# A change to a kernel

A Trainium2 kernel in raw Bass. Each change is traced through the code before it is run; then its result is given, and at the end why.

## The inputs

From the reference program:

~~~python
D_MODEL = 1024
BATCH = 1
SEQ = 128
DEPTH = 2
DEC_BATCH = 1
DEC_SEQ = 512
PAST_LEN = 128
GRID_W = 64
HEAD_DIM = 64
N_RET_HEADS = 8
N_NA_HEADS = 8
RET_WIDTH = N_RET_HEADS * HEAD_DIM
NA_WIDTH = N_NA_HEADS * HEAD_DIM
MIX_WIDTH = RET_WIDTH + NA_WIDTH
IN_WIDTH = 4 * RET_WIDTH + 3 * NA_WIDTH
D_FF = 2816
CONV_W = 3
CHUNK = 128
NA_KH_MAX = 8
NA_KW = 16
NA_QB = 16
NA_KB = 2 * NA_KW
ATTN_QBLOCK = 128
ROPE_BASE = 10000.0
EPS = 1e-6
NEG_INF = -1e9
kernel_name = "hymba_retention_natten_prefix_dit"
_drawn_inputs = setup_inputs
def setup_inputs(seed: int = 0) -> dict:
    key = jax.random.key(seed)
    ks = jax.random.split(key, 24)
    f32 = jnp.float32
    def nrm(k, shape, scale):
        return scale * jax.random.normal(k, shape, f32)
    decay_base = jnp.log(jnp.power(2.0, 5.0 + jnp.arange(N_RET_HEADS, dtype=f32)) - 1.0)
    return {
        'x_prompt': nrm(ks[0], (BATCH, SEQ, D_MODEL), 1.0),
        'x_sample': nrm(ks[1], (DEC_BATCH, DEC_SEQ, D_MODEL), 1.0),
        'c': nrm(ks[2], (DEC_BATCH, D_MODEL), 1.0),
        'cache_na_k': nrm(ks[3], (DEC_BATCH, DEPTH, PAST_LEN, N_NA_HEADS, HEAD_DIM), 1.0),
        'cache_na_v': nrm(ks[4], (DEC_BATCH, DEPTH, PAST_LEN, N_NA_HEADS, HEAD_DIM), 1.0),
        'state_ret_fwd': nrm(ks[5], (DEC_BATCH, DEPTH, N_RET_HEADS, HEAD_DIM, HEAD_DIM), 0.5),
        'state_ret_bwd': nrm(ks[6], (DEC_BATCH, DEPTH, N_RET_HEADS, HEAD_DIM, HEAD_DIM), 0.5),
        'c_ctx': nrm(ks[7], (D_MODEL,), 1.0),
        'ada_w': nrm(ks[8], (DEPTH, D_MODEL, 6 * D_MODEL), 0.5 * D_MODEL ** -0.5),
        'ada_b': nrm(ks[9], (DEPTH, 6 * D_MODEL), 0.02),
        'g_pre_mix': 1.0 + nrm(ks[10], (DEPTH, D_MODEL), 0.05),
        'g_post_mix': 1.0 + nrm(ks[11], (DEPTH, D_MODEL), 0.05),
        'g_pre_ffn': 1.0 + nrm(ks[12], (DEPTH, D_MODEL), 0.05),
        'g_post_ffn': 1.0 + nrm(ks[13], (DEPTH, D_MODEL), 0.05),
        'w_in': nrm(ks[14], (DEPTH, D_MODEL, IN_WIDTH), D_MODEL ** -0.5),
        'ret_decay_fwd': decay_base + nrm(ks[15], (DEPTH, N_RET_HEADS), 0.1),
        'ret_decay_bwd': decay_base + nrm(ks[16], (DEPTH, N_RET_HEADS), 0.1),
        'na_rpb': nrm(ks[17], (DEPTH, N_NA_HEADS, 2 * NA_KH_MAX - 1, 2 * NA_KW - 1), 0.5),
        'w_out': nrm(ks[18], (DEPTH, MIX_WIDTH, D_MODEL), MIX_WIDTH ** -0.5),
        'w_up': nrm(ks[19], (DEPTH, D_MODEL, 2 * D_FF), D_MODEL ** -0.5),
        'conv_w': nrm(ks[20], (DEPTH, CONV_W, 2 * D_FF), CONV_W ** -0.5),
        'conv_b': nrm(ks[21], (DEPTH, 2 * D_FF), 0.02),
        'w_down': nrm(ks[22], (DEPTH, D_FF, D_MODEL), D_FF ** -0.5),
    }
def setup_inputs(seed=0):
    import zlib
    import numpy as np
    out = dict(_drawn_inputs(seed))
    spreads = {}
    factors = {'state_ret_fwd': 8.0, 'state_ret_bwd': 8.0, 'conv_b': 5.187}
    for name, (base, spread) in spreads.items():
        noise = np.random.default_rng([zlib.crc32(name.encode()), seed]).standard_normal(out[name].shape)
        drawn = base * np.exp(spread * noise) if base else spread * noise
        out[name] = jnp.asarray(drawn.astype(out[name].dtype))
    for name, factor in factors.items():
        out[name] = (out[name] * factor).astype(out[name].dtype)
    return out
~~~

## The kernel

This version passes the check below. Parts that the changes do not touch are left out, as marked.

~~~python
from contextlib import ExitStack
import numpy as np
import concourse.bass as bass
from concourse import mybir
F32 = mybir.dt.float32
F32R = mybir.dt.float32r
F16 = mybir.dt.float16
ACT = mybir.ActivationFunctionType
ALU = mybir.AluOpType
AX = mybir.AxisListType
P = 128
D = 1024
DEPTH = 2
CTX = 128
LAT = 512
TOK = CTX + LAT
NT = TOK // P
# ... lines 18 to 20 left out
DH = 64
H = 8
HP = H // 2
F = 2816
KD = D // P
KF = F // P
W = 512
NB_IN = 7
W_IN_COL = [0, 1, 2, 3, 6, 4, 5]
EPS = 1e-6
NEG = -1e9
BIG = 3.0e38
SCALE = DH ** -0.5
CB = 16
NQB = GRID_W // CB
DIST = 7 * P
SLOTS = 4
ADA = 6 * KD
ADA_FIRST = 2 * KD
G_IN = NB_IN * 4
# ... lines 41 to 45 left out
BIAS_ROUND = 12
GS = ADA + GW
ROUNDS = GS // SLOTS
# ... lines 49 to 51 left out
LEAD_ROUNDS = ADA_FIRST // SLOTS
S_OUT0 = NB_IN * 8
S_UP0 = S_OUT0 + G_OUT + 4
S_DOWN0 = S_UP0 + G_UP
S_HALF = (G_DOWN + ADA_FIRST) // 2
assert GS % SLOTS == 0 and GW % SLOTS == 0 and S_HALF % SLOTS == 0 and S_DOWN0 + 2 * S_HALF == GS
assert S_UP0 % SLOTS == 0 and W_UP0 % SLOTS == 0 and ADA_FIRST + 4 * NB_IN + 4 == ADA
# ... lines 59 to 65 stand in the diff
def stream_ada(col):
    if col < ADA_FIRST:
# ... lines 68 to 74 stand in the diff
NBIAS = 5
def key_blocks(jb):
# ... lines 77 to 83 left out
def build(nc, t):
    with ExitStack() as ctx:
        def sem(name):
            return ctx.enter_context(nc.semaphore(name))
        def sb(name, shape, dt=F32, stack=ctx):
            return stack.enter_context(nc.sbuf_tensor(name, shape, dt))
        x = sb("x", [P, NT, D])
# ... lines 91 to 93 left out
        ident = sb("ident", [P, P])
        rope = sb("rope", [P, 2, NT - 1, DH])
        dist = sb("dist", [P, DIST], F16)
        qpos = sb("qpos", [P, 2, LAT], F16)
        kpos = sb("kpos", [P, 2])
        masks = sb("masks", [P, NBIAS, CB])
        cond = sb("cond", [P, 2, D])
        ada_sq = sb("ada_sq", [P, D])
        par = sb("par", [P, NPAR])
        mod = sb("mod", [P, ADA, 2])
        gain = sb("gain", [P, KD, 2])
# ... lines 105 to 108 left out
        lgp = sb("lgp", [P, 2, HP])
        kdec = sb("kdec", [P, 2, H])
        st0 = sb("st0", [P, 2, HP, DH])
        ctx_kT = sb("ctx_kT", [P, HP, P])
# ... lines 113 to 127 left out
        aT_hi = sb("aT_hi", [P, KD, TOK], F32R)
        with ExitStack() as s:
            y_ffn = sb("y_ffn", [P, NT, W], F32, s)
            zt_ffn = sb("zt_ffn", [P, D], F32, s)
        aT_lo = sb("aT_lo", [P, KD, TOK], F32R)
        with ExitStack() as s:
            qT = sb("qT", [P, HP, TOK], F32, s)
# ... lines 135 to 138 left out
            kT = sb("kT", [P, HP, TOK], F32, s)
            vt = sb("vt", [P, NT, H, DH], F32, s)
            sg = sb("sg", [P, NT, W], F32, s)
# ... lines 142 to 151 left out
            with ExitStack() as s2:
# ... lines 153 to 155 left out
                with ExitStack() as s3:
                    oT = sb("oT", [P, HP, TOK], F32, s3)
# ... lines 158 to 161 left out
        with ExitStack() as s:
# ... lines 163 to 165 left out
            zt = sb("zt", [P, D], F32, s)
            gb_mix = sb("gb_mix", [P, 2, D], F32, s)
            sq_mix = sb("sq_mix", [P, D], F32, s)
        with ExitStack() as s:
            m = sb("m", [P, KF, TOK], F32, s)
            cv = sb("cv", [P, 4, TOK], F32, s)
            gb_ffn = sb("gb_ffn", [P, 2, D], F32, s)
            sq_ffn = sb("sq_ffn", [P, W], F32, s)
        bank = [ctx.enter_context(nc.psum_tensor(f"bank{i}", [P, 512], F32)) for i in range(8)]
        CTX_BANK = (4, 7)
        PER, PRIME, LEAD = {}, {}, {}
        def counted(name, per, prime=0, lead=0):
# ... lines 178 to 183 stand in the diff
        raw_full = [counted(f"raw_full{i}", 16 * ROUNDS, 0, 16 * LEAD_ROUNDS) for i in range(SLOTS)]
        raw_free = [counted(f"raw_free{i}", ROUNDS, 1, LEAD_ROUNDS) for i in range(SLOTS)]
        ada_part = counted("ada_part", ADA, 0, ADA_FIRST)
# ... lines 187 to 192 left out
        mod_done = counted("mod_done", 5)
# ... lines 194 to 200 left out
        norm_tp = counted("norm_tp", 2 * KD)
        norm_mod = counted("norm_mod", 2 * KD)
        norm_hi = counted("norm_hi", 2 * KD)
        norm_lo = counted("norm_lo", 2 * KD)
        in_done = counted("in_done", NB_IN * (NT - 1))
# ... lines 206 to 209 left out
        qk_T = counted("qk_T", 4 * NT)
# ... lines 211 to 216 left out
        qf_exp = counted("qf_exp", HP)
        qf_done = counted("qf_done", HP)
# ... lines 219 to 221 left out
        ret_oT = counted("ret_oT", HP + 1)
# ... lines 223 to 233 left out
        mix_lo = counted("mix_lo", 2 * NT)
# ... lines 235 to 245 left out
        gb_done = counted("gb_done", 8)
# ... lines 247 to 261 left out
        primed = sem("primed")
# ... lines 263 to 267 left out
        def at(s_, layer, n):
            return layer * PER[s_] + (n + PRIME[s_] + LEAD[s_])
        def full(s, layer):
            return raw_full[s % SLOTS], at(raw_full[s % SLOTS], layer, 16 * (s // SLOTS + 1))
        def freed(s, layer):
            return raw_free[s % SLOTS], at(raw_free[s % SLOTS], layer, s // SLOTS + 1)
# ... lines 274 to 282 left out
        def qk_bank(b, tt):
# ... lines 284 to 299 stand in the diff
                    rnd = r if layer is None else sp_.snap(layer * ROUNDS + r + LEAD_ROUNDS)
                    for s in range(SLOTS):
# ... lines 302 to 308 stand in the diff
                                 (dec[:, 0, :], t["dec_f"][lay].to_broadcast([P, H])),
                                 (dec[:, 1, :], t["dec_b"][lay].to_broadcast([P, H])),
# ... lines 311 to 313 left out
                    sp_.dma_start(dst, src).then_inc(par_in, 16)
                stream(layer, 0, BIAS_ROUND)
                sp_.dma_start(bias_raw[:], t["bias"][lay].rearrange("o p n -> p (o n)")).then_inc(bias_in, 16)
                sp_.wait_ge(st_done, at(st_done, layer, 1))
                sp_.dma_start(t["st"][lay].rearrange("o p n -> (o p) n"), stt[:]).then_inc(kv_out, 16)
                sp_.wait_ge(in_copied, at(in_copied, layer, 3 * NT))
                sp_.dma_start(t["nv"][lay].rearrange("o p n -> (o p) n"), vn[:, 0, :]).then_inc(kv_out, 16)
                sp_.dma_start(vt[:, 0, :, 0:DH], vn[:, 0, :].rearrange("p (h d) -> p h d", h=H)).then_inc(v_moved, 16)
                for r in range(ROWS):
                    tt, p0 = 1 + r // 2, GRID_W * (r % 2)
                    for jb in range(NQB):
# ... lines 325 to 334 stand in the diff
                sp_.dma_start(dst, x[:, tt, :]).then_inc(y_out, 16)
            sp_.wait_ge(y_out, 16 * NT)
            sp_.wait_ge(kv_out, 16 * 3 * DEPTH)
        @block.gpsimd
        def _(pool):
            for n, (s_, k) in enumerate((s_, k) for s_, k in PRIME.items() if k):
                pool.memset(prime[:, n:n + 1], 0.0).then_inc(s_, k)
            pool.memset(eps[:], EPS).then_inc(primed, 1)
            with pool.Fori(0, DEPTH) as layer:
                pool.wait_ge(bias_in, at(bias_in, layer, 16))
                for e_, part in enumerate([1, 0, 1, 2, 1]):
                    pool.tensor_tensor(
                        bias[:, :, e_, :].rearrange("p h (r c) -> p h r c", c=CB),
                        bias_raw[:].rearrange("p (h r) k -> p h r k", h=H)[:, :, :, part * CB:(part + 1) * CB],
                        masks[:, e_, :].unsqueeze(1).unsqueeze(1).to_broadcast([P, H, ROWS, CB]),
# ... lines 350 to 375 left out
        def blk(ap):
            return ap.rearrange("p (a q) -> p a q", a=4)
        def grid(ap, jb):
            return ap.rearrange("p (r c) -> p r c", c=GRID_W)[:, :, CB * jb:CB * (jb + 1)]
        def tap(i, c, j):
# ... lines 381 to 389 stand in the diff
                act.wait_ge(w_used, at(w_used, layer, g - 3))
                act.activation(w_hi[:, g % 4, 0:n], raw[:, s % 4, 0:n], ACT.Copy).then_inc(hi_done, 1)
            def pre_norm(w, layer):
                for tt in range(NT):
# ... lines 394 to 397 left out
                    act.activation(std[:, tt:tt + 1], ssq[:, 0, tt:tt + 1], ACT.Sqrt, bias=eps[:],
                                   scale=1.0 / D).then_inc(pre_std, 1)
# ... lines 400 to 402 left out
                for k in range(KD):
                    i = KD * w + k
                    act.wait_ge(norm_mod, at(norm_mod, layer, i + 1))
                    act.activation(aT_hi[:, k, :], tf[:, k % 2, :], ACT.Copy).then_inc(norm_hi, 1)
                for g in range(first + 2, first + 4):
                    split_hi(g, layer)
            def toe_table(h, layer):
                if h >= 2:
                    act.wait_ge(ret_p, at(ret_p, layer, 5 * (h - 1)))
                act.activation(toe[:, h % 2, :], dist[:], ACT.Copy, scale=lg[:, 0, h:h + 1]).then_inc(toe_lin, 1)
                act.wait_ge(toe_min, at(toe_min, layer, h + 1))
                act.activation(toe[:, h % 2, :], toe[:, h % 2, :], ACT.Exp).then_inc(toe_exp, 1)
            def query_decay(a, layer):
                if a >= 2:
                    act.wait_ge(ret_av, at(ret_av, layer, 10 * (a - 1)))
                act.activation(qf[:, a % 2, 0, :], qpos[:, 0, :], ACT.Exp, scale=lgp[:, 0, a:a + 1])
                act.activation(qf[:, a % 2, 1, :], qpos[:, 1, :], ACT.Exp,
# ... lines 420 to 423 left out
            def qk_evac(b, layer):
                dst = qT if b in (0, 5) else kT
# ... lines 426 to 429 left out
                for tt in range(NT):
                    act.wait_ge(qk_tp, at(qk_tp, layer, NT * qk_blocks.index(b) + tt + 1))
                    src = blk(bank[qk_bank(b, tt)][:])
                    if b < 2 or tt == 0:
                        act.activation(dst[:, :, tt * P:(tt + 1) * P], src, ACT.Copy, scale=scale).then_inc(qk_T, 1)
                        continue
                    for i in range(2):
                        i_ = act.activation(
                            dst[:, :, P:TOK].rearrange("p a (j r c) -> p a j r c", j=NQB, r=ROWS)[:, :, :, 2 * tt - 2 + i, :],
                            src.rearrange("p a (i j c) -> p a i j c", i=2, j=NQB)[:, :, i, :, :], ACT.Copy, scale=scale)
                    i_.then_inc(qk_T, 1)
            def gate_rows(w, layer):
                gb = gb_ffn if w else gb_mix
                for i in range(4):
                    act.wait_ge(gb_mm, at(gb_mm, layer, 4 * w + i + 1))
                    act.activation(gb[:, i // 2, (i % 2) * W:(i % 2 + 1) * W], bank[GB_BANKS[i]][:],
                                   ACT.Copy).then_inc(gb_done, 1)
            def half_squares(w, n, layer):
                for tt in range(NT):
# ... lines 449 to 454 left out
                    if n == 1:
                        act.wait_ge(y_base, at(y_base, layer, w + 1))
                        act.activation(std[:, tt:tt + 1], ssq[:, 1, tt:tt + 1], ACT.Sqrt, bias=base[:, tt:tt + 1],
                                       scale=1.0 / D).then_inc(post_std, 1)
            with act.Fori(0, DEPTH) as the_layer:
# ... lines 460 to 463 left out
                for b in range(NB_IN):
# ... lines 465 to 469 left out
                    if b == 3:
                        act.wait_ge(lg_step, at(lg_step, layer, LG_ALL))
                        for d in range(2):
                            i_ = act.activation(kdec[:, d, :], lg[:, d, :], ACT.Exp, scale=kpos[:, d:d + 1])
# ... lines 474 to 476 left out
                    for tt in range(NT):
# ... lines 478 to 480 left out
                        src = bank[in_bank(b, tt)][:]
                        if b == 3:
                            act.activation(sg[:, tt, :], src, ACT.Silu).then_inc(in_copied, 1)
                            continue
                        if b == 2:
                            act.activation(vt[:, tt, :, 0:DH], src.rearrange("p (h d) -> p h d", h=H),
                                           ACT.Copy).then_inc(in_copied, 1)
                        else:
                            act.activation((vn if b == 4 else tm)[:, tt, :], src, ACT.Copy).then_inc(in_copied, 1)
                    split_hi(4 * (b + 1) + 3, layer)
                    if b == 3:
                        layer = stage(act, the_layer)
                        for h in range(H):
                            if h + 1 < H:
                                toe_table(h + 1, layer)
                            if h % 2 == 0 and h // 2 + 1 < HP:
# ... lines 497 to 499 left out
                        pair_out(HP - 1, layer)
                        act.activation(oT[:, :, LAT:TOK], blk(bank[4][:]), ACT.Copy).then_inc(ret_oT, 1)
# ... lines 502 to 511 left out
                                           scale=1.0 / DH).then_inc(gn_std, 1)
                qk_evac(6, layer)
# ... lines 514 to 520 stand in the diff
                    if i < NU:
                        jb, h = UNITS[i]
# ... lines 523 to 537 left out
                    if i % 8 == 5 and i >= 8:
                        jb = i // 8 - 1
                        act.wait_ge(na_av, at(na_av, layer, H * (jb + 1)))
                        src = blk(bank[5 + jb % 2][:])
                        if jb == NQB:
                            act.activation(aT_hi[:, HP:KD, 0:P], src, ACT.Copy).then_inc(mix_hi, 1)
                        else:
                            for a in range(HP):
                                e_ = act.activation(grid(aT_hi[:, HP + a, P:TOK], jb),
                                                    src[:, a, :].rearrange("p (r c) -> p r c", c=CB), ACT.Copy)
# ... lines 548 to 553 stand in the diff
                split_hi(W_OUT0 + 7, layer)
                half_squares(0, 1, layer)
                layer = stage(act, the_layer)
                pre_norm(1, layer)
                with act.Fori(0, KF // 2) as j:
                    def gate_silu(c):
                        act.wait_ge(conv_done, at(conv_done, layer, 4 * j + c + 1))
                        act.activation(cv[:, c, :], cv[:, c, :], ACT.Silu).then_inc(silu_done, 1)
                    for c in range(4):
# ... lines 563 to 569 left out
                        act.activation(w_hi[:, c, :], raw[:, c, :], ACT.Copy).then_inc(hi_done, 1)
# ... lines 571 to 577 stand in the diff
                        split_hi(W_DOWN0 + gi + 2, layer)
                    n, i = divmod(gi, len(DOWN_KT))
# ... lines 580 to 584 left out
                    if gi == len(DOWN_KT):
                        half_squares(1, 0, layer)
# ... lines 587 to 594 stand in the diff
                dve.tensor_tensor(w_lo[:, g % 4, 0:n], raw[:, s % 4, 0:n], w_hi[:, g % 4, 0:n].bitcast(F32),
                                  ALU.subtract).then_inc(raw_free[s % 4], 1)
            def ada_products(col, src, slot, start):
                dve.tensor_tensor_reduce(ada_sq[:], src, cond[:, 0, :], 1.0, start, ALU.mult, ALU.add,
                                         mod[:, col, 0:1]).then_inc(ada_part, 1)
                dve.tensor_tensor_reduce(src, src, cond[:, 1, :], 1.0, start, ALU.mult, ALU.add,
                                         mod[:, col, 1:2]).then_inc(raw_free[slot], 1)
            def ada(col, layer):
                s = stream_ada(col)
                dve.wait_ge(*full(s, layer))
                n = col - ADA_FIRST if col >= ADA_FIRST else col + ADA - ADA_FIRST
                dve.wait_ge(ada_part, at(ada_part, layer, n))
                ada_products(col, raw[:, s % 4, :], s % 4, 0.0 if col < ADA_FIRST else par[:, C_AB + col:C_AB + col + 1])
            def times_gain(f0, c0, plus):
                return dve.scalar_tensor_tensor(mod[:, f0:f0 + KD, :], mod[:, f0:f0 + KD, :], plus,
                                                par[:, c0:c0 + KD].unsqueeze(2).to_broadcast([P, KD, 2]),
                                                ALU.add, ALU.mult)
            def pre_norm(w, layer):
                for tt in range(NT):
# ... lines 614 to 617 left out
                    dve.tensor_scalar(diag[:, tt, :], ident[:], rstd[:, tt:tt + 1], None, ALU.mult).then_inc(diag_done, 1)
                if w == 0:
                    dve.tensor_tensor(mod[:, 0:ADA_FIRST, :], mod[:, 0:ADA_FIRST, :],
                                      par[:, C_AB:C_AB + ADA_FIRST].unsqueeze(2).to_broadcast([P, ADA_FIRST, 2]),
                                      ALU.add).then_inc(mod_done, 1)
                    dve.wait_ge(mod_done, at(mod_done, layer, 1))
                    times_gain(KD, C_GM, 1.0).then_inc(mod_done, 1)
                    dve.wait_ge(mod_done, at(mod_done, layer, MOD_PRE))
                else:
                    dve.wait_ge(mod_done, at(mod_done, layer, MOD_ALL))
                sh = 3 * KD * w
# ... lines 629 to 631 left out
                for k in range(KD + 1):
                    i = KD * w + k
                    if k < KD:
                        dve.wait_ge(norm_tp, at(norm_tp, layer, i + 1))
                        if k >= 2:
                            dve.wait_ge(norm_lo, at(norm_lo, layer, i - 1))
                        dve.tensor_scalar(tf[:, k % 2, 0:CTX], bank[CTX_BANK[k % 2]][:, 0:P],
                                          mod[:, sh + KD + k, 0:1], mod[:, sh + k, 0:1], ALU.mult, ALU.add)
                        dve.tensor_scalar(tf[:, k % 2, CTX:TOK], bank[5 + k % 2][:],
                                          mod[:, sh + KD + k, 1:2], mod[:, sh + k, 1:2], ALU.mult,
                                          ALU.add).then_inc(norm_mod, 1)
                    if k >= 1:
                        dve.wait_ge(norm_hi, at(norm_hi, layer, i))
                        dve.tensor_tensor(aT_lo[:, k - 1, :], tf[:, (k - 1) % 2, :], aT_hi[:, k - 1, :].bitcast(F32),
                                          ALU.subtract).then_inc(norm_lo, 1)
# ... lines 647 to 694 left out
            def rotate(b, layer):
                for tt in range(NT):
# ... lines 697 to 706 left out
                    src = ps_[:].rearrange("p (h g e f) -> p h g e f", h=H, g=2, e=2)
# ... lines 708 to 729 left out
            def decay_queries(a, layer):
                dve.wait_ge(qf_exp, at(qf_exp, layer, a + 1))
                dve.tensor_tensor(qf[:, a % 2, :, :], qf[:, a % 2, :, :],
                                  qT[:, a, P:TOK].unsqueeze(1).to_broadcast([P, 2, LAT]), ALU.mult).then_inc(qf_done, 1)
# ... lines 734 to 759 left out
            def group_norm(layer):
                for i in range(NT):
# ... lines 762 to 768 left out
                    dve.tensor_tensor(xc[:, tt, :].rearrange("p (h d) -> p h d", h=H), o,
                                      gn[:, 1, tt, :].unsqueeze(2).to_broadcast([P, H, DH]),
# ... lines 771 to 776 left out
                for i in range(NT):
# ... lines 778 to 783 left out
                    dve.tensor_tensor(x3, x3, gn[:, 3, tt, :].unsqueeze(2).to_broadcast([P, H, DH]),
                                      ALU.mult).then_inc(gn_step, 1)
                    dve.wait_ge(gn_step, at(gn_step, layer, n + 2))
                    dve.tensor_tensor(sg[:, tt, :], xc[:, tt, :], sg[:, tt, :], ALU.mult).then_inc(ret_done, 1)
            def post_norm(w, layer):
                gb, y, z = (gb_ffn, y_ffn, zt_ffn) if w else (gb_mix, y_mix, zt)
                dve.wait_ge(gb_done, at(gb_done, layer, 4 * w + 4))
                for tt in range(NT):
# ... lines 792 to 797 left out
                    src = bank[tt if w else out_bank[1][tt]][:]
                    dve.scalar_tensor_tensor(z[:, 0:W], y[:, tt, :], rstd[:, tt:tt + 1], gb[:, c, 0:W],
                                             ALU.mult, ALU.mult).then_inc(post_y, 1)
                    dve.scalar_tensor_tensor(z[:, W:D], src, rstd[:, tt:tt + 1], gb[:, c, W:D],
# ... lines 802 to 804 left out
            def first_half(w, layer):
                y = y_ffn if w else y_mix
                for tt in range(NT):
                    dve.wait_ge(y_sq, at(y_sq, layer, 2 * NT * w + tt + 1))
# ... lines 809 to 814 stand in the diff
                if col:
# ... lines 816 to 821 stand in the diff
                lg_in = dec[:].rearrange("p a h -> p (a h)")
# ... lines 823 to 826 left out
                for b in range(NB_IN):
                    layer = stage(dve, the_layer)
# ... lines 829 to 837 stand in the diff
                    if b == 2:
                        decays(layer)
                    if b == 3:
                        toe_lower(0, layer)
# ... lines 842 to 861 stand in the diff
                dve.wait_ge(kv_out, at(kv_out, layer, 48))
                for i in range(NU + 6):
                    if i < NU:
# ... lines 865 to 873 left out
                        else:
# ... lines 875 to 877 left out
                                                     -1.0, BIG, ALU.add, ALU.min, cmax[:, i % 4, 1:2]).then_inc(na_c, 1)
# ... lines 879 to 884 stand in the diff
                        sum_, r_ = esum[:, u % 4, 0:1], 2 * u
# ... lines 886 to 895 left out
                    if i % 8 == 5 and i >= 8:
                        jb = i // 8 - 1
                        dve.wait_ge(mix_hi, at(mix_hi, layer, NT + jb + 1))
                        src = blk(bank[5 + jb % 2][:])
                        if jb == NQB:
                            dve.tensor_tensor(aT_lo[:, HP:KD, 0:P], src, aT_hi[:, HP:KD, 0:P].bitcast(F32),
                                              ALU.subtract).then_inc(mix_lo, 1)
                        else:
                            for a in range(HP):
                                i_ = dve.tensor_tensor(grid(aT_lo[:, HP + a, P:TOK], jb),
                                                       src[:, a, :].rearrange("p (r c) -> p r c", c=CB),
                                                       grid(aT_hi[:, HP + a, P:TOK].bitcast(F32), jb), ALU.subtract)
                            i_.then_inc(mix_lo, 1)
# ... lines 909 to 937 left out
                for gi in range(G_DOWN):
                    if 2 <= gi and gi + 2 < G_DOWN:
                        n, i = divmod(gi + 2, len(DOWN_KT))
                        if i >= 4:
                            ada(ADA_FIRST // 2 * n + i - 4, layer)
# ... lines 943 to 950 left out
                        first_half(1, layer)
# ... lines 952 to 958 stand in the diff
                return pe.matmul(out, lh, rh, start=False, stop=stop)
            def pre_norm_tp(w, layer):
                for k in range(KD):
                    i = KD * w + k
                    if k == 0:
                        pe.wait_ge(diag_done, at(diag_done, layer, NT * w + NT))
                    if k >= 2:
                        pe.wait_ge(norm_mod, at(norm_mod, layer, i - 1))
# ... lines 967 to 972 left out
            def qk_transposes(b, tts, layer):
# ... lines 974 to 978 left out
                for tt in tts:
                    n = NT * qk_blocks.index(b) + tt
                    if tt >= 2:
                        pe.wait_ge(qk_T, at(qk_T, layer, n - 1))
                    out = bank[qk_bank(b, tt)]
                    for a in range(HP):
                        i_ = pe.transpose(out[:, a * P:(a + 1) * P], tm[:, tt, a * P:(a + 1) * P], ident[:])
                    i_.then_inc(qk_tp, 1)
            def bank_free(b, tt, layer):
                if b == 0:
                    if tt == 4:
                        pe.wait_ge(norm_mod, at(norm_mod, layer, KD))
# ... lines 991 to 1003 left out
                if tt < 2 and b - 2 in qk_blocks:
                    pe.wait_ge(qk_T, at(qk_T, layer, NT * qk_blocks.index(b - 2) + NT))
                n = NT * b + tt - 7
                if b == 1 and tt < 2:
                    pe.wait_ge(norm_mod, at(norm_mod, layer, KD))
# ... lines 1009 to 1012 left out
            def in_granule(b, q, layer):
                g = 4 * b + q
                pe.wait_ge(*freed(stream_of(g), layer))
                for tt in range(NT):
# ... lines 1017 to 1019 left out
                    for kk in range(2):
                        k = 2 * q + kk
                        if b == 0 and tt == 0:
                            pe.wait_ge(norm_lo, at(norm_lo, layer, k + 1))
# ... lines 1024 to 1061 left out
            def retention(layer):
# ... lines 1063 to 1076 left out
                pe.wait_ge(ret_oT, at(ret_oT, layer, HP + 1))
                for i in range(NT):
                    for a in range(HP):
                        i_ = pe.transpose(bank[i][:, a * P:(a + 1) * P], oT[:, a, i * P:(i + 1) * P], ident[:])
# ... lines 1081 to 1101 left out
            def na_transposes(u, layer):
# ... lines 1103 to 1106 left out
                for i in range(n):
                    i_ = pe.transpose(bank[3 + u % 2][:, i * P:(i + 1) * P], sp[:, u % 4, i * P:(i + 1) * P], ident[:])
                i_.then_inc(na_t, 1)
            def na_values(u, layer):
# ... lines 1111 to 1114 left out
                if h == 0 and jb >= 2:
                    pe.wait_ge(mix_lo, at(mix_lo, layer, NT + jb - 1))
# ... lines 1117 to 1122 left out
                i_.then_inc(na_av, 1)
            def gate_rows(w, layer):
# ... lines 1125 to 1130 stand in the diff
            with pe.Fori(0, DEPTH) as the_layer:
                layer = stage(pe, the_layer)
                pre_norm_tp(0, layer)
                for b in range(NB_IN):
# ... lines 1135 to 1147 left out
                        retention(stage(pe, the_layer))
                qk_transposes(6, range(NT), layer)
# ... lines 1150 to 1167 stand in the diff
                        na_values(i - 4, layer)
                layer = stage(pe, the_layer)
# ... lines 1170 to 1181 stand in the diff
                            i_ = mm3(bank[tt][:], aT_hi[:, k, tok], aT_lo[:, k, tok],
                                     w_hi[:, g % 4, kk * W:(kk + 1) * W], w_lo[:, g % 4, kk * W:(kk + 1) * W],
                                     k == 0, k == KD - 1)
# ... lines 1185 to 1188 left out
                for tt in range(NT):
# ... lines 1190 to 1193 left out
                    for q in range(4):
                        g = W_OUT0 + 4 + q
                        if tt == 0:
                            pe.wait_ge(*freed(stream_of(g), layer))
                        for kk in range(2):
                            k = 2 * q + kk
                            i_ = mm3(bank[out_bank[1][tt]][:], aT_hi[:, k, tok], aT_lo[:, k, tok],
                                     w_hi[:, g % 4, kk * W:(kk + 1) * W], w_lo[:, g % 4, kk * W:(kk + 1) * W],
                                     k == 0, k == KD - 1)
# ... lines 1203 to 1205 left out
                        i_.then_inc(y_done, 1)
# ... lines 1207 to 1217 stand in the diff
                                pe.matmul(out, wl, aT_hi[:, k, tok], start=k == 0, stop=False)
                            for out, tok in outs:
                                pe.matmul(out, wh, aT_lo[:, k, tok], start=False, stop=False)
                            for out, tok in outs:
# ... lines 1222 to 1228 stand in the diff
                        s = stream_down(i)
                        pe.wait_ge(raw_free[s % 4], at(raw_free[s % 4], layer, S_HALF // 4 * n + (s // 4 + 1)))
                        pe.wait_ge(mlo_done, at(mlo_done, layer, KF * n + (kts[-1] + 1)))
                        for tt in range(NT):
# ... lines 1233 to 1240 stand in the diff
                                i_ = mm3(bank[tt][:], m_hi[:, q, tok], m_lo[:, q, tok],
# ... lines 1242 to 1252 left out
def constants():
# ... lines 1254 to 1262 left out
    rope = np.stack([cos.reshape(LAT, DH), sin.reshape(LAT, DH)])
    rope = rope.reshape(2, NT - 1, P, DH).transpose(2, 0, 1, 3)
    p = np.arange(P)
    dist = np.arange(DIST)[None, :] - 3 * P - p[:, None]
    i = np.arange(LAT)
    qpos = np.broadcast_to(np.stack([i + 1, LAT - i])[None], (P, 2, LAT))
    kpos = np.stack([P - 1 - p, p], 1)
# ... lines 1270 to 1276 left out
    masks = np.where(ok, 0.0, NEG)
    return {n: np.ascontiguousarray(v, dtype=np.float16 if n in ("dist", "qpos") else f) for n, v in
            dict(ident=np.eye(P), rope=rope, dist=dist, qpos=qpos, kpos=kpos, masks=masks).items()}
def layout(inp):
    a = constants()
    f = np.float32
    a["xp"], a["xs"] = inp["x_prompt"][0], inp["x_sample"][0]
    a["cond"] = np.stack([inp["c_ctx"], inp["c"][0]]).reshape(1, 2 * D)
    par = np.zeros((DEPTH, NPAR, P), f)
    lead = np.zeros((ADA_FIRST, P, 1024), f)
    stream = np.zeros((DEPTH, GS, P, 1024), f)
# ... lines 1288 to 1338 left out
~~~

## The check

Each version is built for the chip and then run in the instruction-level simulator with its race detector on. The run must end, and the outputs must be finite and agree with the reference within bounds. A version can fail by a data race, a semaphore race, a deadlock, NaN or inf, wrong values, a read of memory that it has not written, or a refusal by the build. The simulator fills memory that was never written with NaN and refuses most reads of bytes that still belong to an earlier tile.

## Change 1, to the kernel above

~~~diff
--- before.py
+++ after.py
@@ -59,7 +59,7 @@
 def stream_in(b, q):
     return 8 * b + (q if q < 2 else q + 2)
 def stream_out(q):
-    return S_OUT0 + q + (4 if q >= 4 else 0)
+    return S_OUT0 + q + 2 * min(q // 2, 2)
 def stream_down(q):
     n, i = divmod(q, len(DOWN_KT))
     return S_DOWN0 + S_HALF * n + (i if i < 4 else 2 * i - 3)
@@ -68,7 +68,7 @@
         n, i = divmod(col, ADA_FIRST // 2)
         return S_DOWN0 + S_HALF * n + 4 + 2 * i
     b, q = divmod(col - ADA_FIRST, 4)
-    return 8 * b + (q + 2 if q < 2 else q + 4) if b < NB_IN else S_OUT0 + 4 + q
+    return 8 * b + (q + 2 if q < 2 else q + 4)
 C_TAP, C_CB, C_AB, C_GM, C_GF, C_PM, C_PF = 0, 132, 176, 224, 232, 240, 248
 NPAR = 256
 UNITS = [(jb, h) for jb in range(NQB + 1) for h in range(H)]
@@ -178,6 +178,7 @@
             s_ = sem(name)
             PER[s_], PRIME[s_], LEAD[s_] = per, prime, lead
             return s_
+        cond_in = sem("cond_in")
         const_in = sem("const_in")
         y_out = sem("y_out")
         cond_silu = sem("cond_silu")
@@ -284,16 +285,13 @@
             return (NT * (b + 2) + tt % 2) % 7
         qk_blocks = [0, 1, 5, 6]
         GB_BANKS = [5, 6, 7, 4]
+        MIX_BANKS = [3, 4, 5, 6, 3]
         NA_BANKS = [0, 1, 2, 7]
         RET_BANKS = [5, 6, 7, 2, 3]
         out_bank = [[0, 1, 2, 3, 4], [5, 6, 7, 0, 1]]
         @block.sync
         def _(sp_):
-            for dst, src in [(ident[:], t["ident"]), (rope[:], t["rope"]), (dist[:], t["dist"]), (qpos[:], t["qpos"]),
-                             (kpos[:], t["kpos"]), (masks[:], t["masks"]),
-                             (cond[:].rearrange("p c d -> p (c d)"), t["cond"].to_broadcast([P, 2 * D])),
-                             (x[:, 0, :], t["xp"]), (x[:, 1:NT, :], t["xs"].rearrange("(i p) d -> p i d", p=P))]:
-                sp_.dma_start(dst, src).then_inc(const_in, 16)
+            sp_.dma_start(cond[:].rearrange("p c d -> p (c d)"), t["cond"].to_broadcast([P, 2 * D])).then_inc(cond_in, 16)
             sp_.wait_ge(primed, 1)
             def stream(layer, first, last):
                 with sp_.Fori(first, last) as r:
@@ -302,7 +300,12 @@
                         src = t["stream"][s, bass.ds(rnd, 1), :, :].rearrange("o p n -> p (o n)")
                         sp_.wait_ge(raw_free[s], rnd + 1)
                         sp_.dma_start(raw[:, s, :], src).then_inc(raw_full[s], 16)
-            stream(None, 0, LEAD_ROUNDS)
+            stream(None, 0, 1)
+            for dst, src in [(ident[:], t["ident"]), (rope[:], t["rope"]), (dist[:], t["dist"]), (qpos[:], t["qpos"]),
+                             (kpos[:], t["kpos"]), (masks[:], t["masks"]),
+                             (x[:, 0, :], t["xp"]), (x[:, 1:NT, :], t["xs"].rearrange("(i p) d -> p i d", p=P))]:
+                sp_.dma_start(dst, src).then_inc(const_in, 16)
+            stream(None, 1, LEAD_ROUNDS)
             with sp_.Fori(0, DEPTH) as layer:
                 lay = bass.ds(layer, 1)
                 for dst, src in [(par[:], t["par"][lay].rearrange("o p n -> p (o n)")),
@@ -325,10 +328,10 @@
                         sp_.dma_start(vt[CB * r:CB * (r + 1), 1 + jb, :, 0:DH],
                                       vn[p0 + CB * jb:p0 + CB * (jb + 1), tt, :].rearrange("p (h d) -> p h d", h=H)
                                       ).then_inc(v_moved, 16)
-                stream(layer, BIAS_ROUND, BIAS_ROUND + 3)
+                stream(layer, BIAS_ROUND, BIAS_ROUND + 4)
                 sp_.wait_ge(in_copied, at(in_copied, layer, 4 * NT + 1))
                 sp_.dma_start(t["nk"][lay].rearrange("o p n -> (o p) n"), tm[:, 0, :]).then_inc(kv_out, 16)
-                stream(layer, BIAS_ROUND + 3, ROUNDS)
+                stream(layer, BIAS_ROUND + 4, ROUNDS)
             for tt in range(NT):
                 sp_.wait_ge(x_done, DEPTH * 2 * NT + NT + tt + 1)
                 dst = t["yp"] if tt == 0 else t["ys"][(tt - 1) * P:tt * P, :]
@@ -381,9 +384,10 @@
             return par[:, bass.ds(2 * j + (C_TAP + (i * 2 + c % 2) * KF + c // 2), 1)]
         @block.scalar
         def _(act):
-            act.wait_ge(const_in, 16 * 9)
+            act.wait_ge(cond_in, 16)
+            act.activation(cond[:], cond[:], ACT.Silu).then_inc(cond_silu, 1)
+            act.wait_ge(const_in, 16 * 8)
             act.wait_ge(primed, 1)
-            act.activation(cond[:], cond[:], ACT.Silu).then_inc(cond_silu, 1)
             def split_hi(g, layer):
                 s, n = stream_of(g), width(g)
                 act.wait_ge(*full(s, layer))
@@ -514,7 +518,7 @@
                 layer = stage(act, the_layer)
                 for tt in range(NT):
                     act.wait_ge(mix_tp, at(mix_tp, layer, tt + 1))
-                    act.activation(aT_hi[:, 0:HP, tt * P:(tt + 1) * P], blk(bank[3 + tt % 2][:]),
+                    act.activation(aT_hi[:, 0:HP, tt * P:(tt + 1) * P], blk(bank[MIX_BANKS[tt]][:]),
                                    ACT.Copy).then_inc(mix_hi, 1)
                 layer = stage(act, the_layer)
                 for i in range(NU + 6):
@@ -548,6 +552,7 @@
                             e_.then_inc(mix_hi, 1)
                 layer = stage(act, the_layer)
                 gate_rows(0, layer)
+                gate_rows(1, layer)
                 for g in range(W_OUT0 + 4, W_OUT0 + 7):
                     split_hi(g, layer)
                 half_squares(0, 0, layer)
@@ -571,7 +576,6 @@
                         if c == 2:
                             gate_silu(1)
                     gate_silu(3)
-                gate_rows(1, layer)
                 layer = stage(act, the_layer)
                 for gi in range(G_DOWN):
                     if 2 <= gi and gi + 2 < G_DOWN:
@@ -587,8 +591,6 @@
                 half_squares(1, 1, layer)
         @block.vector
         def _(dve):
-            dve.wait_ge(const_in, 16 * 9)
-            dve.wait_ge(primed, 1)
             def split_lo(g, layer):
                 s, n = stream_of(g), width(g)
                 dve.wait_ge(hi_done, at(hi_done, layer, g + 1))
@@ -809,6 +811,7 @@
                     dve.tensor_copy(y[:, tt, :], bank[tt][:]).then_inc(y_copied, 1)
                 dve.wait_ge(y_sq, at(y_sq, layer, 2 * NT * w + NT))
                 dve.tensor_scalar(base[:], ssq[:, 0, :], 1.0 / D, EPS, ALU.mult, ALU.add).then_inc(y_base, 1)
+            dve.wait_ge(primed, 1)
             dve.wait_ge(cond_silu, 1)
             for col in range(ADA_FIRST):
                 dve.wait_ge(raw_full[col % 4], 16 * (col // 4 + 1))
@@ -816,6 +819,7 @@
                     dve.wait_ge(ada_part, col)
                 ada_products(col, raw[:, col % 4, :], col % 4, 0.0)
             dve.wait_ge(raw_free[(ADA_FIRST - 1) % 4], 1 + LEAD_ROUNDS)
+            dve.wait_ge(const_in, 16 * 8)
             with dve.Fori(0, DEPTH) as the_layer:
                 layer = stage(dve, the_layer)
                 dve.wait_ge(par_in, at(par_in, layer, 96))
@@ -829,9 +833,8 @@
                     col = ADA_FIRST + 4 * (b + 1)
                     split_lo(4 * (b + 1), layer)
                     split_lo(4 * (b + 1) + 1, layer)
-                    if b + 1 < NB_IN:
-                        ada(col, layer)
-                        ada(col + 1, layer)
+                    ada(col, layer)
+                    ada(col + 1, layer)
                     split_lo(4 * (b + 1) + 2, layer)
                     if b < 2:
                         rotate(b, layer)
@@ -842,20 +845,17 @@
                         toe_diagonal(0, layer)
                         decay_queries(0, layer)
                     split_lo(4 * (b + 1) + 3, layer)
-                    for i in range(0 if b + 1 == NB_IN else 2, 4):
-                        ada(col + i, layer)
+                    if b + 1 < NB_IN:
+                        ada(col + 2, layer)
+                        ada(col + 3, layer)
                     if b == 3:
                         retention(stage(dve, the_layer))
                         group_norm(stage(dve, the_layer))
-                dve.wait_ge(*freed(stream_ada(ADA - 1), layer))
-                times_gain(4 * KD, C_GF, 1.0).then_inc(mod_done, 1)
-                times_gain(2 * KD, C_PM, 0.0).then_inc(mod_done, 1)
-                times_gain(5 * KD, C_PF, 0.0).then_inc(mod_done, 1)
                 layer = stage(dve, the_layer)
                 for tt in range(NT):
                     dve.wait_ge(mix_hi, at(mix_hi, layer, tt + 1))
                     dst = (slice(None), slice(0, HP), slice(tt * P, (tt + 1) * P))
-                    dve.tensor_tensor(aT_lo[dst], blk(bank[3 + tt % 2][:]), aT_hi[dst].bitcast(F32),
+                    dve.tensor_tensor(aT_lo[dst], blk(bank[MIX_BANKS[tt]][:]), aT_hi[dst].bitcast(F32),
                                       ALU.subtract).then_inc(mix_lo, 1)
                 layer = stage(dve, the_layer)
                 dve.wait_ge(bias_done, at(bias_done, layer, NBIAS))
@@ -879,6 +879,13 @@
                             dve.wait_ge(na_c, at(na_c, layer, i + 1))
                             dve.tensor_tensor(nmax[:, i % 4:i % 4 + 1], cmax[:, i % 4, 0:1], cmax[:, i % 4, 1:2],
                                               ALU.min).then_inc(na_m, 1)
+                    if i in (10, 20):
+                        ada(ADA - 3 + i // 10, layer)
+                    if i == 30:
+                        dve.wait_ge(*freed(stream_ada(ADA - 1), layer))
+                        times_gain(4 * KD, C_GF, 1.0).then_inc(mod_done, 1)
+                        times_gain(2 * KD, C_PM, 0.0).then_inc(mod_done, 1)
+                        times_gain(5 * KD, C_PF, 0.0).then_inc(mod_done, 1)
                     if 1 <= i <= NU:
                         u = i - 1
                         n = P * (1 + len(key_blocks(UNITS[u][0])[0]))
@@ -952,7 +959,7 @@
                 post_norm(1, layer)
         @block.tensor
         def _(pe):
-            pe.wait_ge(const_in, 16 * 9)
+            pe.wait_ge(const_in, 16 * 8)
             def mm3(out, lh, ll, rh, rl, start, stop):
                 pe.matmul(out, ll, rh, start=start, stop=False)
                 pe.matmul(out, lh, rl, start=False, stop=False)
@@ -1125,6 +1132,8 @@
                 for i in range(4):
                     c, n = i // 2, i % 2
                     for f in range(4):
+                        if w and f == 0:
+                            pe.wait_ge(gb_done, at(gb_done, layer, i + 1))
                         v_ = mod[:, (5 if w else 2) * KD + 4 * n + f, c:c + 1].to_broadcast([P, P])
                         i_ = pe.matmul(bank[GB_BANKS[i]][:, f * P:(f + 1) * P], v_, ident[:], start=True, stop=True)
                     i_.then_inc(gb_mm, 1)
@@ -1150,18 +1159,21 @@
                 layer = stage(pe, the_layer)
                 for tt in range(NT):
                     pe.wait_ge(ret_done, at(ret_done, layer, NT))
-                    if tt >= 2:
-                        pe.wait_ge(mix_lo, at(mix_lo, layer, tt - 1))
+                    if tt == 2:
+                        pe.wait_ge(qk_T, at(qk_T, layer, 4 * NT))
+                    if tt == 4:
+                        pe.wait_ge(mix_lo, at(mix_lo, layer, 1))
                     for a in range(HP):
-                        i_ = pe.transpose(bank[3 + tt % 2][:, a * P:(a + 1) * P], sg[:, tt, a * P:(a + 1) * P], ident[:])
+                        i_ = pe.transpose(bank[MIX_BANKS[tt]][:, a * P:(a + 1) * P], sg[:, tt, a * P:(a + 1) * P], ident[:])
                     i_.then_inc(mix_tp, 1)
                 layer = stage(pe, the_layer)
                 pe.wait_ge(qk_T, at(qk_T, layer, 4 * NT))
-                pe.wait_ge(mix_lo, at(mix_lo, layer, NT))
                 pe.wait_ge(v_moved, at(v_moved, layer, PER[v_moved]))
                 for i in range(NU + 4):
                     if i < NU:
                         na_scores(i, layer)
+                    if i == 3:
+                        pe.wait_ge(mix_lo, at(mix_lo, layer, NT))
                     if 3 <= i < NU + 3:
                         na_transposes(i - 3, layer)
                     if i >= 4:
@@ -1170,12 +1182,13 @@
                 pe.wait_ge(mix_lo, at(mix_lo, layer, 2 * NT))
                 pe.wait_ge(mod_done, at(mod_done, layer, MOD_ALL))
                 gate_rows(0, layer)
+                gate_rows(1, layer)
                 for q in range(4):
                     g = W_OUT0 + q
                     pe.wait_ge(*freed(stream_of(g), layer))
                     for tt in range(NT):
                         if q == 0 and tt == 4:
-                            pe.wait_ge(gb_done, at(gb_done, layer, 4))
+                            pe.wait_ge(gb_done, at(gb_done, layer, 8))
                         tok = slice(tt * P, (tt + 1) * P)
                         for kk in range(2):
                             k = 2 * q + kk
@@ -1207,11 +1220,13 @@
                 layer = stage(pe, the_layer)
                 pre_norm_tp(1, layer)
                 with pe.Fori(0, KF // 2) as j:
-                    pe.wait_ge(norm_lo, at(norm_lo, layer, 2 * KD))
+                    pe.wait_ge(norm_mod, at(norm_mod, layer, 2 * KD - 1))
                     for c in range(4):
                         pe.wait_ge(raw_free[c], at(raw_free[c], layer, j + (S_UP0 // 4 + 1)))
                         pe.wait_ge(conv_done, at(conv_done, layer, 4 * j + c - 3))
                         for k in range(KD):
+                            if c == 0:
+                                pe.wait_ge(norm_lo, at(norm_lo, layer, KD + k + 1))
                             wh, wl = w_hi[:, c, k * P:(k + 1) * P], w_lo[:, c, k * P:(k + 1) * P]
                             outs = ((bank[c][:, 0:TH], slice(0, TH)), (bank[4 + c][:, 0:TH], slice(TH, TOK)))
                             for out, tok in outs:
@@ -1222,7 +1237,6 @@
                                 i_ = pe.matmul(out, wh, aT_hi[:, k, tok], start=False, stop=k == KD - 1)
                         i_.then_inc(w_used, 1)
                 pe.wait_ge(conv_done, at(conv_done, layer, G_UP))
-                gate_rows(1, layer)
                 layer = stage(pe, the_layer)
                 with pe.Fori(0, 2) as n:
                     for i, kts in enumerate(DOWN_KT):
@@ -1233,8 +1247,6 @@
                             if i == 0:
                                 pe.wait_ge(y_copied, at(y_copied, layer, NT * n + (tt + 1)))
                                 pe.wait_ge(y_sq, at(y_sq, layer, NT * n + (NT + tt + 1)))
-                            if i == 0 and tt == 4:
-                                pe.wait_ge(gb_done, at(gb_done, layer, 8))
                             for kk, kt in enumerate(kts):
                                 q = kt % 4
                                 tok = slice(tt * P, (tt + 1) * P)
~~~

### Trace

1. Hunks in order.
- `stream_out` / `stream_ada`: stream positions 56..67 are permuted.
- New semaphore `cond_in`; new `MIX_BANKS = [3, 4, 5, 6, 3]`.
- sync: `cond` load first, lead round 0, eight constant loads, lead rounds 1..3. The `nk` store moves behind round 15.
- scalar: Silu of `cond` waits only on `cond_in`. Mix copies read `MIX_BANKS`. `gate_rows(1)` moves before the output projection.
- vector: `const_in` wait moves behind the lead columns. The last two ada columns go to NA trips 10 and 20, and the three `times_gain` calls to trip 30.
- tensor: new waits in gate rows, mix transposes and NA; the up projection starts earlier; the `gb_done` wait in the down loop goes.

2. Stream positions. S_OUT0 = 56. `q + 2 * min(q // 2, 2)` gives 0,1,4,5,8,9,10,11, so weights sit at 56,57,60,61,64..67. For b = 7, `8 * b + (q + 2 if q < 2 else q + 4)` gives 58,59,62,63. There is no overlap or hole. The host packing is left out, so whether it calls these functions is unseen.

3. Do frees stay in stream order per slot? Vector at b = 6 runs split_lo(28), split_lo(29) (56,57), ada(44), ada(45) (58,59), split_lo(30), split_lo(31) (60,61). Trip i=10 gives `ADA - 3 + 1` = 46 (position 62) and i=20 gives 47 (63). Slot 0 frees 56,60,64; slot 2 frees 58,62,66; slot 3 frees 59,63,67. The counts in `freed` therefore match. The `ada_part` waits are n = 30 and 31, in unbroken sequence, so `ada_sq` is also protected.

4. Could sync deadlock? g = 30 now sits in round 15, and `in_copied` 4*NT+1 = 21 is the first copy of b = 6. Any scalar split of g = 30 placed ahead of that copy needs round 15. Sync now loads through `BIAS_ROUND + 4`, that is rounds 12..15, before waiting for 21. Round 15 needs positions 56..59 freed, which vector does with split_lo(28), split_lo(29), ada(44), ada(45), none needing round 15. Vector's `kv_out` 48 wait before NA is met because the `nk` store precedes round 16. Round 16 slots 2 and 3 wait for trips 10 and 20, whose data is already in round 15. No cycle forms.

5. Startup. The constants list has eight DMAs: ident, rope, dist, qpos, kpos, masks and two for x. All three printed waits are 16 * 8. `cond` has its own semaphore, and vector reads it after `cond_silu`. Lead columns touch only raw, cond, `ada_sq` and mod. Scalar's Silu does not read `eps`. Rounds 0 and 1..3 cover LEAD_ROUNDS = 4.

6. Pool reads `masks` with no `const_in` wait before its loop. Is that still ordered? It waits for `bias_in`, whose DMA follows stream rounds 0..11. In layer 0, r = 1 needs `raw_free` at 6, beyond the prime and four lead frees. That free comes from vector inside the layer loop, past its new `const_in` wait. The path therefore still includes all constants.

7. Mix banks. tt = 0,1 use 3,4 as before. tt = 2,3 use 5,6. `qk_bank(6, tt)` = (40 + tt%2)%7 = 5 or 6, read by scalar in `qk_evac(6)`. The new `qk_T` wait for 4*NT at tt == 2 covers those reads; they precede scalar's mix work. tt = 4 reuses bank 3 after `mix_lo` 1, which itself follows `mix_hi` 1, so both readers of tt = 0 are finished.

8. NA before `mix_lo` NT. Scores 0..3 write `NA_BANKS` 0,1,2,7, disjoint from 3..6. Transposes to `3 + u % 2` begin at i = 3, directly behind the moved wait; values to banks 5,6 begin at i = 4. Could scalar's earlier NA work overwrite retention scratch? The mix transposes already waited for `ret_done` NT, the final group-norm products. What vector still has open reads only banks and aT tiles.

9. Deferred modulation. `times_gain(5 * KD)` reads columns 40..47. Trip 30 waits for position 63's free, attached to the second product of column 47. VectorE's queue is FIFO, and that wait covers the latest producer. Increments are still 2 + 3 = 5, and tensor waits MOD_ALL after NA. Nothing printed in NA needs those columns.

10. Gate rows back to back. For w = 1, each i waits `gb_done` i+1, so bank `GB_BANKS[i]` was copied before overwrite. Scalar does its first four copies without needing w = 1, so no cycle. Output tt = 4 uses bank 4 after `gb_done` 8; the second half's 5,6,7 follow that wait. The down loop's bank 4 is now covered by `conv_done` G_UP.

11. `gb_ffn` is written while the mix tiles are live. Do they alias? In its stack m takes 22*640*4 = 56320 bytes and cv 10240, so `gb_ffn` lies at 66560..74752 from the common base. The mix stack's visible tiles take 4096 + 8192 + 4096 = 16384, and `y_mix`, if NT by W fp32, 10240. Lines 163 to 165 are left out, so the exact end is unseen, but the named tiles stay far below 66560. Older NA tenants are finished: the copy follows `mix_lo` 2*NT, reached on vector's last NA trip 45. The `m` and `cv` writes do not touch `gb_ffn`.

12. Early up projection. `norm_mod` 15 means k = 0..6 are read. The even banks 4 and 5 are then free; k = 7 still holds 7 and 6. c = 0 writes only banks 0 and 4. Each k waits `norm_lo` KD+k+1, which follows `norm_hi`, so both aT halves exist. At k = 7 the wait is 16, before c = 1 takes bank 5, c = 2 bank 6 and c = 3 bank 7. Later j trips pass these waits at once. This respects the Trainium skill's PSUM rule that no two engines touch one bank and quadrant together.

13. Weighing. No printed line yields a race or cycle. The riskiest new access is the early `gb_ffn` write, closed by the 66560-byte offset apart from the hidden mix lines; next is bank 4 at c = 0, closed by `norm_mod` 2*KD - 1. Host packing and the hidden stack are the remaining doubt. The forecast is a pass.

Verdict before the run: it passes the check (chance of passing: 84 in 100).

### Result

The version passed the check.

## Why change 1 passed

A near version failed with a data race:

~~~text
PsumBankConflict: PSUM bank conflict (core 0): DVE READ(bank4) and the earlier PE WRITE(bank4) both use PSUM bank 4, partitions 0-31, and nothing orders them: the earlier instruction is PE instruction #1764 and engine DVE is only synchronized with PE instructions through #1747.
Prior Instruction I-7827 :  PE Matmult out=[dt.float32@bank4_set:[[512, 128], [1, 320]]] in=[dt.float32r@aT_hi_set+960:[[5120, 128], [1, 320]], dt.float32r@w_hi_set+128:[[4096, 128], [1, 128]]] start_tensor_calc=False stop_tensor_calc=False tile_size=(128, 128) tile_position=(0, 0) 
[cut]
~~~

From that version to this one:

~~~diff
--- before.py
+++ after.py
@@ -1221,4 +1221,5 @@
                 pre_norm_tp(1, layer)
                 with pe.Fori(0, KF // 2) as j:
+                    pe.wait_ge(norm_mod, at(norm_mod, layer, 2 * KD - 1))
                     for c in range(4):
                         pe.wait_ge(raw_free[c], at(raw_free[c], layer, j + (S_UP0 // 4 + 1)))
~~~

The easiest place to break is the start of the up projection. `pre_norm` for `w` = 1 reads `bank[CTX_BANK[k % 2]]`, bank 4 for even k, last at k = 6. The `tensor_scalar` that directly follows that read, the one on bank 5, increments `norm_mod` to 15 in the layer. The up matmuls with c = 0 write `bank[c]` and `bank[4 + c]`, banks 0 and 4.

The per-k wait on `norm_lo` at KD + k + 1 orders the aT data. At k = 0 it asks for 9, and at k = 1 for 10, while the k = 6 read of bank 4 can still be to come. `pe.wait_ge(norm_mod, at(norm_mod, layer, 2 * KD - 1))` asks for 15 and so covers the k = 6 read.

The near version lacks only that line. Its message names a PE write of bank 4 with `aT_hi_set+960` (640 + 320) and `w_hi_set+128`: k = 1, second token half, c = 0, against a DVE read of bank 4. The message does not give the k of that read. Banks 5, 6 and 7 are first written at c = 1 to 3, after the k = 7 wait for 16.

The deciding rule is from the message and the Trainium skill's PSUM page: two engines on one bank and quadrant must be ordered.

On a chip. No chip run of this version is shown, and a pass in the simulator leaves that open.

The trace in hindsight. The forecast was right. Step 12 decided it, and step 13 named bank 4 at c = 0 among the riskiest accesses, with the line the near version lacks. Recounted: positions 56, 57, 60, 61, 64..67; columns 46 and 47 with `ada_part` n = 30 and 31; `raw_free` 6; `qk_bank(6, tt)` 5 or 6; 56320 + 10240 = 66560; last NA trip 45. Step 2's host packing, step 4's place of the g = 30 split and step 11's mix stack rested on left-out lines; the pass settles them for this checker only.

To carry over. When a coarse wait before a matmul loop is split into per-k waits on operand data, check separately that the last reader of each PSUM bank the loop writes is still waited for, since the data waits alone may cover only early readers.
